# A change to a kernel

A Trainium2 kernel in raw Bass. Each change is traced through the code before it is run; then its result is given, and at the end why.

## The inputs

From the reference program:

~~~python
D_MODEL = 2048
BATCH = 1
SEQ = 512
DEPTH = 1
GRID_W = 64
CTX_LEN = 256
MLA_HEADS = 6
MLA_NOPE = 128
MLA_ROPE = 64
MLA_V = 128
MLA_Q_LORA = 512
MLA_KV_LORA = 256
ML_HEADS = 4
ML_DH = 192
ML_CHUNK = 64
ML_CONV = 3
NA_HEADS = 4
NA_DH = 128
NA_KR = 8
NA_KC = 16
D_FF = 256 * ((8 * D_MODEL // 3 + 255) // 256)
FFN_CONV = 3
ROPE_BASE = 10000.0
EPS = 1e-6
Q_BLOCK = 128
N_MOD = 6
MLA_W = MLA_HEADS * MLA_V
ML_W = ML_HEADS * ML_DH
NA_W = NA_HEADS * NA_DH
D_MIX = MLA_W + ML_W + NA_W
IN_SIZES = (MLA_Q_LORA, MLA_KV_LORA, MLA_ROPE, ML_W, ML_W, ML_W, ML_W, 2 * ML_HEADS, 2 * ML_HEADS, NA_W, NA_W, NA_W)
D_IN = sum(IN_SIZES)
IN_OFFSETS = tuple(sum(IN_SIZES[:i + 1]) for i in range(len(IN_SIZES) - 1))
kernel_name = 'hybrid_mla_mlstm_natten_convffn_dit'
_drawn_inputs = setup_inputs
def setup_inputs(seed: int = 0) -> dict:
    key = jax.random.key(seed)
    ks = jax.random.split(key, 25)
    f32 = jnp.float32
    L = DEPTH
    def nrm(i, shape, scale):
        return jax.random.normal(ks[i], shape, f32) * scale
    return {
        'x': nrm(0, (BATCH, SEQ, D_MODEL), 1.0),
        'c': nrm(1, (BATCH, D_MODEL), 1.0),
        'ctx': nrm(2, (BATCH, CTX_LEN, D_MODEL), 1.0),
        'c_ctx': nrm(3, (D_MODEL,), 1.0),
        'ada_w': nrm(4, (L, D_MODEL, N_MOD * D_MODEL), 0.5 * D_MODEL ** -0.5),
        'ada_b': nrm(5, (L, N_MOD * D_MODEL), 0.02),
        'norm1_g': 1.0 + nrm(6, (L, D_MODEL), 0.02),
        'norm2_g': 1.0 + nrm(7, (L, D_MODEL), 0.02),
        'w_in': nrm(8, (L, D_MODEL, D_IN), D_MODEL ** -0.5),
        'mla_q_norm': 1.0 + nrm(9, (L, MLA_Q_LORA), 0.02),
        'mla_kv_norm': 1.0 + nrm(10, (L, MLA_KV_LORA), 0.02),
        'mla_w_uq': nrm(11, (L, MLA_Q_LORA, MLA_HEADS * (MLA_NOPE + MLA_ROPE)), MLA_Q_LORA ** -0.5),
        'mla_w_uk': nrm(12, (L, MLA_KV_LORA, MLA_HEADS * MLA_NOPE), MLA_KV_LORA ** -0.5),
        'mla_w_uv': nrm(13, (L, MLA_KV_LORA, MLA_HEADS * MLA_V), MLA_KV_LORA ** -0.5),
        'ml_conv_w': nrm(14, (L, ML_CONV, 2 * ML_W), ML_CONV ** -0.5),
        'ml_conv_b': nrm(15, (L, 2 * ML_W), 0.02),
        'ml_i_bias': nrm(16, (L, 2, ML_HEADS), 0.1),
        'ml_f_bias': jnp.linspace(3.0, 6.0, ML_HEADS, dtype=f32) + nrm(17, (L, 2, ML_HEADS), 0.1),
        'na_rpb': nrm(18, (L, NA_HEADS, 2 * NA_KR - 1, 2 * NA_KC - 1), 0.1),
        'w_out': nrm(19, (L, D_MIX, D_MODEL), D_MIX ** -0.5),
        'ffn_w_up': nrm(20, (L, D_MODEL, 2 * D_FF), D_MODEL ** -0.5),
        'ffn_conv_w': nrm(21, (L, FFN_CONV, 2 * D_FF), FFN_CONV ** -0.5),
        'ffn_conv_b': nrm(22, (L, 2 * D_FF), 0.02),
        'ffn_w_down': nrm(23, (L, D_FF, D_MODEL), D_FF ** -0.5),
        'final_norm_g': 1.0 + nrm(24, (D_MODEL,), 0.02),
    }
def setup_inputs(seed=0):
    import zlib
    import numpy as np
    out = dict(_drawn_inputs(seed))
    spreads = {}
    factors = {'ctx': 3.367,
     'ada_b': 2.983,
     'norm1_g': 8.0,
     'norm2_g': 8.0,
     'mla_q_norm': 8.0,
     'mla_kv_norm': 8.0,
     'mla_w_uq': 3.843,
     'mla_w_uk': 4.146,
     'ml_conv_w': 2.955,
     'ml_conv_b': 64.0,
     'ml_i_bias': 28.896,
     'na_rpb': 8.0,
     'ffn_conv_b': 8.0,
     'final_norm_g': 8.212}
    for name, (base, spread) in spreads.items():
        noise = np.random.default_rng([zlib.crc32(name.encode()), seed]).standard_normal(out[name].shape)
        drawn = base * np.exp(spread * noise) if base else spread * noise
        out[name] = __import__('jax').numpy.asarray(drawn.astype(out[name].dtype))
    for name, factor in factors.items():
        out[name] = (out[name] * factor).astype(out[name].dtype)
    return out
~~~

## The kernel

This version passes the check below. Parts that the changes do not touch are left out, as marked.

~~~python
from contextlib import ExitStack
import concourse.bass as bass
from concourse import mybir
F32 = mybir.dt.float32
F32R = mybir.dt.float32r
ACT = mybir.ActivationFunctionType
ALU = mybir.AluOpType
AX_X = mybir.AxisListType.X
P = 128
DM, SEQ, CTX = 2048, 512, 256
TOK = SEQ + CTX
KT = DM // P
GRID_W = 64
ROWS = SEQ // GRID_W
MLA_H, NOPE, ROPE, MLA_V, Q_LORA, KV_LORA = 6, 128, 64, 128, 512, 256
# ... lines 16 to 57 left out
CONVS = [u for u, kind in enumerate(KINDS) if kind == "conv"]
VU = [u for u, kind in enumerate(KINDS) if kind == "value"]
# ... lines 60 to 68 left out
    def at(self, name, shape, offset, dt=F32):
# ... lines 70 to 80 left out
def build_program(nc, A, out):
    outer = ExitStack()
    with outer:
        def sb(name, shape, dt=F32, ctx=outer):
            return ctx.enter_context(nc.sbuf_tensor(name, shape, dt))
        def ps(name, shape, ctx):
            return ctx.enter_context(nc.psum_tensor(name, shape, F32))
        def sem(name):
            return outer.enter_context(nc.semaphore(name))
# ... lines 90 to 98 left out
        gfcol = sb("gfcol", [P, KT])
# ... lines 100 to 120 left out
        ends = stage_front(nc, A, sb, ps, front_sem, sem, proj, vtok, ones, eps, mod, bias_ada, g1col, g2col, gfcol, sc_ffn, lat)
        stage_mix(nc, A, sb, ps, sem, proj, vtok, mix, ones, eps, front, spent, ends, lat, early)
        stage_tail(nc, A, out, ground, ps, sem, ones, eps, mod, sc_ffn, gfcol, early)
def stage_front(nc, A, sb, ps, sem, pool_sem, proj, vtok, ones, eps, mod, bias_ada, g1col, g2col, gfcol, sc_ffn, lat):
# ... lines 125 to 129 left out
    with ExitStack() as ctx:
# ... lines 131 to 153 left out
        ssum, rstd = flat0[:, 0:TOK], flat0[:, TOK:2 * TOK]
# ... lines 155 to 170 left out
        rt = sem("n_root_done")
        rs = sem("n_rstd_done")
# ... lines 173 to 198 left out
        stored = [sem(f"i_stored{s}") for s in range(2)]
# ... lines 200 to 208 left out
        slot_free, done, last = [], [0, 0], [None, None]
        for e in range(NI):
# ... lines 211 to 213 left out
            else:
                done[e % 2] += 1
                last[e % 2] = (stored[e % 2], 16 * done[e % 2])
        ends += [(v_st, 16 * len(VU))] + [(stored[s], 16 * done[s]) for s in range(2)]
        with nc.Block() as block:
# ... lines 219 to 255 left out
            def _(pool):
# ... lines 257 to 261 left out
                pool.dma_start(gfcol[:, :], A["normf"]).then_inc(c_ld, 16)
# ... lines 263 to 283 left out
            def split_hi(act, u, s, i):
# ... lines 285 to 287 left out
                nc.scalar.activation(w_hi[s][:, :, :], raw[s][:, :, :], ACT.Copy).then_inc(hi_ok, 1)
            def store(act, e, slot, row, width):
                act.wait_ge(ev_ok, e + 1)
                act.dma_start(proj[bass.ds(row, P), 0:width], st[slot][:, 0:width]).then_inc(stored[slot], 16)
# ... lines 292 to 295 left out
            def take(act, u):
# ... lines 297 to 299 left out
                if KINDS[u] == "conv":
# ... lines 301 to 303 left out
                    nc.scalar.activation(st[slot][:, 0:w], pt[s][:, 0:w], ACT.Identity, bias=cw[:, c, 3:4],
                                         scale=cw[:, c, 1:2]).then_inc(mid_ok, 1)
                else:
                    nc.scalar.activation(st[slot][:, 0:w], pt[s][:, 0:w], ACT.Sigmoid if KINDS[u] == "gate" else ACT.Copy
                                         ).then_inc(ps_ok[s], 1)
            def give(act, u):
                s, slot, w = u % 2, (u + NF) % 2, width_of(u)
                if u - 1 in VU:
# ... lines 312 to 315 left out
                    nc.scalar.activation(vs[:, :, :].rearrange("p k c -> p (k c)"),
                                         px[:, 2 * (n % 2):2 * (n % 2) + 2, :].rearrange("p a c -> p (a c)")[:, 0:TOK],
                                         ACT.Copy).then_inc(vt_ok, 1)
# ... lines 319 to 327 left out
                act.dma_start(proj[row_at(u):row_at(u) + P, 0:w], st[slot][:, 0:w]).then_inc(stored[slot], 16)
            def first_out(act, e, n):
# ... lines 330 to 333 left out
                if e >= 2:
                    act.wait_ge(stored[e % 2], 16 * (e // 2))
                t = st[e % 2]
                if n < 2:
                    nc.scalar.activation(t[:, :], pt[n][:, 0:TOK], ACT.Copy).then_inc(ev_ok, 1)
                elif n < NFB:
                    nc.scalar.activation(t[:, 0:SEQ], px[:, n - 2, :], ACT.Copy).then_inc(half_ok, 1)
                    nc.scalar.activation(t[:, SEQ:TOK], pt[n - 2][:, TOK:1024], ACT.Copy).then_inc(ev_ok, 1)
                    act.wait_ge(half_ok, n - 1)
                else:
                    nc.scalar.activation(t[:, 0:SEQ], px[:, 2, :], ACT.Copy).then_inc(ev_ok, 1)
                store(act, e, e % 2, (n if n < NFB else NB) * P, TOK if n < NFB else SEQ)
            @block.scalar
            def _(act):
# ... lines 348 to 358 left out
                nc.scalar.activation(rstd[:, 0:SEQ], px[:, 0, :], ACT.Sqrt, bias=eps[:, 0:1],
                                     scale=1.0 / DM).then_inc(rt, 1)
                nc.scalar.activation(rstd[:, SEQ:TOK], px[:, 1, 0:CTX], ACT.Sqrt, bias=eps[:, 0:1],
                                     scale=1.0 / DM).then_inc(rt, 1)
                act.wait_ge(acc_ok, KT)
                for j in range(KT):
# ... lines 365 to 367 left out
                    nc.scalar.activation(st[j % 2][:, 0:2 * P], px[:, 3, 0:2 * P], ACT.Copy).then_inc(row_ok, 1)
# ... lines 369 to 371 left out
                    nc.scalar.activation(wf_hi[:, j % 3, :, :], wf[:, j % 3, :, :], ACT.Copy).then_inc(wfh, 1)
                    act.wait_ge(fl, 2 * (j + 1))
                    nc.scalar.activation(hn_hi[:, j, :], x32(j), ACT.Copy).then_inc(hh, 1)
                split_hi(act, 0, 0, 0)
                act.wait_ge(tr, KT)
                for e, n in enumerate(ORDER):
                    first_out(act, e, n)
                def ada_copy(r):
# ... lines 380 to 382 left out
                    nc.scalar.activation(rows_sb.rearrange("p (a c) -> p a c", a=2), px[:, 0:2, :],
                                         ACT.Copy).then_inc(rows_ok, 1)
                act.wait_ge(pro_mm, KT)
                split_hi(act, 1, 1, 0)
                for u in range(REST):
                    if u == REST - 1:
                        act.wait_ge(mod_ok, 2)
                        act.wait_ge(lat["q_ld"], 16)
                        for k in range(Q_LORA // P):
                            nc.scalar.activation(lat["qg"][:, k, :], lat["ql"][:, k, :], ACT.Copy, scale=lat["gq"][:, k:k + 1]
# ... lines 393 to 407 left out
            def ada_step(dve, k, g):
# ... lines 409 to 413 left out
                if isinstance(k, int) and k == 0:
                    nc.vector.tensor_scalar(acc[g], ada[g % 2], col, None, ALU.mult).then_inc(ada_ok, 1)
                else:
                    nc.vector.scalar_tensor_tensor(acc[g], ada[g % 2], col, acc[g], ALU.mult, ALU.add).then_inc(ada_ok, 1)
            @block.vector
            def _(dve):
# ... lines 420 to 426 left out
                dve.wait_ge(rt, 1)
                nc.vector.reciprocal(rstd[:, 0:SEQ], rstd[:, 0:SEQ]).then_inc(rs, 1)
                dve.wait_ge(rt, 2)
                nc.vector.reciprocal(rstd[:, SEQ:TOK], rstd[:, SEQ:TOK]).then_inc(rs, 1)
                dve.wait_ge(rs, 2)
                def normed(k):
                    nc.vector.tensor_tensor(x32(k), x32(k), rstd, ALU.mult).then_inc(xn, 1)
                normed(0)
                dve.wait_ge(c_ld, 128)
                for j in range(KT):
# ... lines 437 to 443 left out
                    nc.vector.tensor_scalar(scl[:, j, :], mod[:, KT + j, :], 1.0, g1col[:, j:j + 1], ALU.add,
                                            ALU.mult).then_inc(md, 1)
                    dve.wait_ge(md, 3 * j + 3)
                    dve.wait_ge(xn, j + 1)
                    for n, (a, b) in enumerate(((0, SEQ), (SEQ, TOK))):
                        nc.vector.tensor_scalar(x32(j, a, b), x32(j, a, b), scl[:, j, n:n + 1], mod[:, j, n:n + 1],
                                                ALU.mult, ALU.add).then_inc(fl, 1)
# ... lines 451 to 464 left out
                def outer_taps(u):
# ... lines 466 to 471 left out
                    for w in (0, 2):
                        for n, (a, b) in enumerate(spans):
                            to, frm = (slice(a + 1, b), slice(a, b - 1)) if w == 0 else (slice(a, b - 1), slice(a + 1, b))
                            y = st[slot][:, to]
                            ins = nc.vector.scalar_tensor_tensor(y, pt[s][:, frm], cw[:, c, w:w + 1], y, ALU.mult, ALU.add)
# ... lines 477 to 505 left out
                nc.vector.scalar_tensor_tensor(sc_ffn[:, :], mod[:, 4 * KT:5 * KT, 0], 1.0, g2col[:, :], ALU.add,
                                               ALU.mult).then_inc(mod_ok, 1)
# ... lines 508 to 513 left out
            def product(pe, i, s, both):
# ... lines 515 to 520 left out
                for k in range(KT):
                    for n, (w, x) in enumerate(((w_hi, hn_hi), (w_hi, hn_lo), (w_lo, hn_hi))):
# ... lines 523 to 527 left out
            def first_products(pe, k, part):
                pe.wait_ge(hl, k + 1)
                pe.wait_ge(wfl, k + 1)
                if k == 0:
                    pe.wait_ge(rt, 2)
                for e, t in tuple(enumerate(ORDER))[part]:
                    lat = pt[t][:, 0:SEQ] if t < 2 else px[:, t - 2, :]
                    for n, (w, x) in enumerate(((wf_hi, hn_hi), (wf_hi, hn_lo), (wf_lo, hn_hi))):
# ... lines 536 to 677 left out
def stage_mla(nc, A, arena, ps, sem, proj, ones, eps, ident, rqs, rows_st, front, spent, ends, ml, lat):
# ... lines 679 to 709 left out
    rt = sem("a_root_done")
    rs = sem("a_rstd_done")
# ... lines 712 to 733 left out
    with ExitStack() as c2:
# ... lines 735 to 737 left out
        with nc.Block() as block:
# ... lines 739 to 778 left out
            def _(act):
# ... lines 780 to 783 left out
                def read(j):
                    kind, n = JOBS[j]
                    act.wait_ge(up, j + 1)
                    if kind == "qn":
                        nc.scalar.activation(q_n[:, n, :], pj[j % 2][:, 0:SEQ], ACT.Copy).then_inc(ev[j % 2], 1)
                    elif kind == "kn":
                        nc.scalar.activation(k_n[:, n, :], pj[j % 2][:, 0:TOK], ACT.Copy).then_inc(ev[j % 2], 1)
                    else:
                        half = MLA_H * MLA_V // 2
                        nc.scalar.activation(v[:, n, :].rearrange("p (a c) -> p a c", a=2),
                                             pj[j % 2][:, :].rearrange("p (a c) -> p a c", a=2)[:, :, 0:half],
                                             ACT.Copy).then_inc(ev[j % 2], 1)
                for j, (kind, n) in enumerate(JOBS):
                    if j == 2:
                        act.wait_ge(ss_ok, 1)
                        nc.scalar.activation(rqs[:, :], sum_ps[0][:, 0:QT], ACT.Sqrt, bias=eps[:, 0:1],
                                             scale=1.0 / Q_LORA).then_inc(rt, 1)
                        act.wait_ge(ss_ok, 2)
                        nc.scalar.activation(rk[:, :], sum_ps[1][:, 0:TOK], ACT.Sqrt, bias=eps[:, 0:1],
                                             scale=1.0 / KV_LORA).then_inc(rt, 1)
                    if kind != "qr":
                        read(j)
                    if j == 2:
                        act.wait_ge(abs_ok, 1)
                        nc.scalar.activation(E, E, ACT.Exp, scale=-1.0).then_inc(exp_ok, 1)
# ... lines 809 to 811 left out
                    if (kind, n) == ("v", 0):
                        act.wait_ge(r_ld, 160)
                        act.wait_ge(m_ok, 1)
                        nc.scalar.activation(emr[0:4, :], M[0:4, CTX:TOK], ACT.Exp, scale=-1.0).then_inc(em_ok, 1)
                    if (kind, n) == ("v", 1):
                        nc.scalar.activation(emr[32:36, :], M[32:36, CTX:TOK][:, ::-1], ACT.Exp, scale=-1.0).then_inc(em_ok, 1)
            @block.vector
            def _(dve):
# ... lines 820 to 832 left out
                nc.vector.scalar_tensor_tensor(E, GF, -1.0, GF, ALU.mult, ALU.max).then_inc(abs_ok, 1)
                then(nc.vector.tensor_scalar(GI, GI, gb[:, 0:1], None, ALU.add))
                dve.wait_ge(rt, 1)
                nc.vector.reciprocal(rqs[:, :], rqs[:, :]).then_inc(rs, 1)
                dve.wait_ge(rs, 1)
                nc.vector.tensor_scalar(rqs[:, :], rqs[:, :], MLA_SCALE, None, ALU.mult).then_inc(rs, 1)
                dve.wait_ge(rt, 2)
                nc.vector.reciprocal(rk[:, :], rk[:, :]).then_inc(rs, 1)
                dve.wait_ge(rs, 3)
                dve.wait_ge(exp_ok, 1)
                nc.vector.tensor_scalar(U1, E, 1.0, None, ALU.add).then_inc(onep_ok, 1)
                for n in range(KK):
                    nc.vector.scalar_tensor_tensor(kl[:, n, :], kl[:, n, :], gk[:, n:n + 1], rk[:, :], ALU.mult,
                                                   ALU.mult).then_inc(nk_ok, 1)
# ... lines 847 to 849 left out
                then(nc.vector.reciprocal(M, M))
                then(nc.vector.tensor_tensor(L, L, E, ALU.mult))
                then(nc.vector.tensor_tensor(L, L, M, ALU.mult))
                then(nc.vector.scalar_tensor_tensor(E, U1, 0.0, E, ALU.is_equal, ALU.mult))
# ... lines 854 to 856 left out
                for i in range(PAIR):
                    j = MLA_H + i
                    dve.wait_ge(up, j + 1)
                    nc.vector.tensor_tensor(q_r[:, i, :], pj[j % 2][:, 0:SEQ], rope[:, 0, 0:SEQ], ALU.mult).then_inc(rp, 1)
                    nc.vector.tensor_tensor(t1[:, 0:SEQ], pj[j % 2][:, 512:512 + SEQ], rope[:, 1, 0:SEQ],
                                            ALU.mult).then_inc(ev[j % 2], 1)
# ... lines 863 to 866 left out
                nc.vector.tensor_tensor(k_r[:, :], kr[0][:, :], rope[:, 0, :], ALU.mult).then_inc(rp, 1)
                nc.vector.tensor_tensor(t1[:, :], kr[1][:, :], rope[:, 1, :], ALU.mult).then_inc(rp, 1)
# ... lines 869 to 879 left out
                then(nc.vector.tensor_tensor_scan(B, E, LS, 0.0, ALU.mult, ALU.add))
# ... lines 881 to 904 left out
            def _(pe):
                for j, (kind, n) in enumerate(JOBS):
# ... lines 907 to 955 left out
def stage_heads(nc, A, arena, ps, sem, proj, vtok, mix, ident, ones, rqs, rows_st, mla, ml, na, early):
    with ExitStack() as ctx:
        banks = ps("m_banks", [P, 8, SEQ], ctx)
        def bank(a, n=1):
# ... lines 960 to 985 left out
        with nc.Block() as block:
            @block.sync
            def _(sp):
# ... lines 989 to 1023 left out
                sp.wait_ge(one.stored[0], 16 * (MLA_H // 2))
                sp.wait_ge(one.stored[1], 16 * (MLA_H // 2))
# ... lines 1026 to 1028 left out
                sp.wait_ge(two.stored, 16 * ML_H)
# ... lines 1030 to 1089 left out
            def _(act):
                def head_out(h):
                    if h >= 2:
                        act.wait_ge(one.stored[h % 2], 16 * (h // 2))
                    nc.scalar.activation(one.o[h % 2][:, :], bank(6), ACT.Copy).then_inc(one.oe_ok, 1)
                    act.wait_ge(one.oe_ok, h + 1)
                    act.dma_start(mix[h * P:(h + 1) * P, :], one.o[h % 2][:, :]).then_inc(one.stored[h % 2], 16)
# ... lines 1097 to 1100 left out
                for n in range(2):
                    act.wait_ge(one.stored[n], 16 * (MLA_H // 2))
                def head_high(h):
                    if h == 0:
                        act.wait_ge(two.hg_ok, 2 * ML_H)
                    nc.scalar.activation(x_hi[:, LOADED + h, :], bank(2), ACT.Copy).then_inc(three.oe_ok, 1)
                def after(u):
                    if u == 10:
                        act.wait_ge(early["w_ld"], 16)
                        nc.scalar.activation(w_hi[:, :, :], w_raw[:, :, :], ACT.Copy).then_inc(early["hi_ok"], 1)
                    if u >= 11:
                        for k in range(3 * (u - 11), min(3 * (u - 11) + 3, LOADED)):
# ... lines 1113 to 1116 left out
                            nc.scalar.activation(x_hi[:, k, :], x_raw[:, k, :], ACT.Copy).then_inc(early["mh_ok"], 1)
# ... lines 1118 to 1120 left out
def softmax(nc, arena, at, sem, tag, heads, score, v, scale, bias, ident, lag, s_ps, t_ps, o_ps):
# ... lines 1122 to 1125 left out
    pn = [arena.at(f"{tag}_normed{n}", [P, TOK], at + 3072 * n) for n in range(lag)]
# ... lines 1127 to 1129 left out
    mx, nm, rsum, rinv = (arena.at(f"{tag}_{n}", [P, UNITS], at + 96 * i) for i, n in enumerate(("max", "negmax", "sum", "inv")))
# ... lines 1131 to 1148 left out
    f.stored = None if bias else [sem(f"{tag}_stored{n}") for n in range(2)]
    def tensor(pe, drain=None, after=None, ready=None):
# ... lines 1151 to 1159 left out
        for u in range(UNITS + lag):
# ... lines 1161 to 1170 left out
            if u >= lag:
# ... lines 1172 to 1176 left out
                for k in range(KEYT):
                    mm = nc.tensor.transpose(t_ps[:, k * P:(k + 1) * P], pn[w % lag][:, k * P:(k + 1) * P], ident[:, :])
# ... lines 1179 to 1182 left out
    def vector(dve, after=None, head_low=None):
# ... lines 1184 to 1190 left out
        def inverse(u):
            dve.wait_ge(e_ok, u + 1)
            nc.vector.reciprocal(rinv[:, u:u + 1], rsum[:, u:u + 1]).then_inc(r_ok, 1)
# ... lines 1194 to 1196 left out
        for u in range(UNITS + lag):
            if u < UNITS:
                dve.wait_ge(s_ok, u + 1)
                if bias:
                    if u >= 2:
                        dve.wait_ge(e_ok, u - 1)
                    nc.vector.scalar_tensor_tensor(sc[u % 2][:, 0:SEQ], s_ps[u % 2][:, 0:SEQ], scale,
                                                   bias(u // QT, u % QT), ALU.mult, ALU.add).then_inc(mx_ok, 1)
                    nc.vector.tensor_scalar(sc[u % 2][:, SEQ:TOK], s_ps[u % 2][:, SEQ:TOK], scale, None,
                                            ALU.mult).then_inc(b_ok, 1)
# ... lines 1207 to 1210 left out
                else:
                    nc.vector.tensor_reduce(mx[:, u:u + 1], s_ps[u % 2][:, 0:TOK], AX_X, ALU.max).then_inc(mx_ok, 1)
                    dve.wait_ge(mx_ok, u + 1)
                    nc.vector.tensor_scalar(nm[:, u:u + 1], mx[:, u:u + 1], scale(u % QT), -1.0, ALU.mult,
                                            ALU.mult).then_inc(nm_ok, 1)
# ... lines 1216 to 1228 left out
    def gpsimd(pool, after=None):
        for u in range(UNITS):
# ... lines 1231 to 1233 left out
            nc.gpsimd.tensor_scalar(pn[u % lag][:, :], pr[u % lag][:, :], rinv[:, u:u + 1], None, ALU.mult).then_inc(n_ok, 1)
            if after:
                after(u)
    def scalar(act, head_out, drain=None, after=None):
        def turned(w):
# ... lines 1239 to 1242 left out
            nc.scalar.activation(pT[h % 2][:, 0:4, t * P:(t + 1) * P],
                                 t_ps[:, 0:4 * P].rearrange("p (k q) -> p k q", q=P), ACT.Copy).then_inc(ta_ok, 1)
# ... lines 1245 to 1251 left out
        for u in range(UNITS + lag):
            if lag == 3 and u >= lag:
                turn_and_out(u)
            if u < UNITS:
# ... lines 1256 to 1258 left out
                src, k = (sc[u % 2][:, :], 1.0) if bias else (s_ps[u % 2][:, 0:TOK], scale(u % QT))
                nc.scalar.activation(pr[u % lag][:, :], src, ACT.Exp, bias=nm[:, u:u + 1], scale=k,
# ... lines 1261 to 1270 left out
def mlstm(nc, arena, sem, ml, bank, ident, ones):
# ... lines 1272 to 1308 left out
    stored = f.stored = sem("g_stored")
# ... lines 1310 to 1313 left out
        at = 0
# ... lines 1315 to 1322 left out
    def put(sp, h, mix):
        sp.wait_ge(hg_ok, 2 * (h + 1))
        r = MLA_H * MLA_V + h * ML_D
        sp.dma_start(mix[r:r + ML_D, :].rearrange("(a p) t -> p a t", p=HALF), ho[:, :, :]).then_inc(stored, 16)
    def added(pool, h):
        if h >= 1:
            pool.wait_ge(stored, 16 * h)
# ... lines 1330 to 1332 left out
    def gated(pool, h):
        for n in range(2):
            pool.wait_ge(ha_ok, 2 * h + n + 1)
            nc.gpsimd.tensor_tensor(ho[:, n, :], ho[:, n, :], og[:, 2 * h + n, :], ALU.mult).then_inc(hg_ok, 1)
# ... lines 1337 to 1366 left out
        at = 0
# ... lines 1368 to 1372 left out
    def scalar(act):
        def read_sums(h):
# ... lines 1375 to 1377 left out
            for d in range(2):
                for n in range(2):
                    nc.scalar.activation(num[:, 2 * d + n, :], o_ps[d][n], ACT.Copy).then_inc(oe_ok, 1)
# ... lines 1381 to 1386 left out
    def floors(dve, h):
# ... lines 1388 to 1390 left out
        for d in range(2):
# ... lines 1392 to 1394 left out
            nc.vector.scalar_tensor_tensor(dinv[DEN, d, :], num[DEN, 2 * d, :], -1.0, emb[DEN, ML_H * d + h, :],
                                           ALU.mult, ALU.max).then_inc(d_ok, 1)
# ... lines 1397 to 1399 left out
    def invert(dve, h, d):
        dve.wait_ge(d_ok, 4 * h + 3 + d)
        nc.vector.reciprocal(dinv[DEN, d, :], dinv[DEN, d, :]).then_inc(i_ok, 1)
    def invert_columns(dve):
        dve.wait_ge(cd_ok, 1)
        nc.vector.reciprocal(rcol[:, :], b_ps[:, 0:2 * QT]).then_inc(ci_ok, 1)
        dve.wait_ge(ci_ok, 1)
        for d in range(2):
            for t in range(QT):
                n = QT * d + t
                ins = nc.vector.tensor_scalar(dinv[:, d, t * P:(t + 1) * P], ident[:, :], rcol[:, n:n + 1], None, ALU.mult)
            ins.then_inc(i_ok, 1)
    def scaled(dve, h, d):
        dve.wait_ge(bc_ok, 2 * h + d + 1)
        dve.wait_ge(oe_ok, 4 * (h + 1))
        for n in range(2):
            a = num[0:HALF, 2 * d + n, :]
            nc.vector.tensor_tensor(a, a, b_ps[0:HALF, :], ALU.mult).then_inc(h_ok, 1)
    def vector(dve):
        def products(n):
# ... lines 1420 to 1422 left out
            if st >= QT:
                both = ring[s][:, :].rearrange("p (d t) -> p d t", d=2)
                nc.vector.scalar_tensor_tensor(both, s_ps[n % 3].unsqueeze(1).to_broadcast([P, 2, SEQ]), ML_SCALE,
                                               both, ALU.mult, ALU.mult).then_inc(a_ok, 1)
                return
            w1, w0 = lat_widths(st)
            for dst, frm in ((slice(0, w1), slice(0, w1)), (slice(w1, w1 + w0), slice(st * P, SEQ))):
                nc.vector.scalar_tensor_tensor(ring[s][:, dst], s_ps[n % 3][:, frm], ML_SCALE, ring[s][:, dst], ALU.mult,
                                               ALU.mult).then_inc(a_ok, 1)
        for n in range(UNITS):
            products(n)
            h, i = n // KEYT - 1, n % KEYT
            if h >= 0:
                if i == 0:
                    floors(dve, h)
                elif i < 3:
                    invert(dve, h, i - 1)
                elif i < 5:
                    scaled(dve, h, i - 3)
    def finish(dve, u):
# ... lines 1443 to 1447 left out
        elif u < 4:
            scaled(dve, h, u - 2)
# ... lines 1450 to 1508 left out
def stage_tail(nc, A, out, ground, ps, sem, ones, eps, mod, sc_ffn, gfcol, early):
# ... lines 1510 to 1515 left out
    with ExitStack() as ctx:
# ... lines 1517 to 1531 left out
        t4 = [ground.at(f"f_t4_{n}", [P, w, SEQ // 2], at) for n, (w, at) in enumerate(((2, 11776), (2, 208512), (4, 138880)))]
# ... lines 1533 to 1538 left out
        u_hi, u_lo, u_raw = ([[ground.at(f"f_u_{n}{b}_{j}", [P, SEQ], at + skip, kind) for j, at in enumerate(u_at[b])] for b in range(2)]
# ... lines 1540 to 1542 left out
        rstd = ssum[:, :]
# ... lines 1544 to 1547 left out
        pn = [ps(f"f_pn{n}", [P, SEQ], ctx) for n in range(2)]
# ... lines 1549 to 1554 left out
        rt = sem("f_root_done")
        rs = sem("f_rstd_done")
# ... lines 1557 to 1559 left out
        w_ld = [early["w_ld"], sem("f_w_loaded1")]
        hi_ok, lo_ok = early["hi_ok"], early["lo_ok"]
        mm_ok = sem("f_mm_done")
        mid_ok = sem("f_conv_middle")
        left_ok = sem("f_conv_left")
        ev_ok = sem("f_psum_read")
        gate_ok = sem("f_gate_silu")
        u_ok = sem("f_u_full")
# ... lines 1568 to 1573 stand in the diff
        th_ok = sem("f_form_hi_done")
        tl_ok = sem("f_form_lo_done")
        sd_ok = sem("f_shift_step_done")
        sl = [sem(f"f_block_loaded{n}") for n in range(2)]
        bs_ok = sem("f_block_summed")
        bh_ok = sem("f_block_hi_done")
        bl_ok = sem("f_block_lo_done")
        pq_ok = sem("f_part_done")
# ... lines 1582 to 1590 left out
        stored = sem("f_stored")
        F0 = KT
        HALF_T = SEQ // 2
        EARLY, LATE = slice(0, HALF_T), slice(HALF_T, SEQ)
        SUM_AT = 4
        def item(n):
            k, at = n % KT, EARLY if n < KT else LATE
            return k, at, h[:, k, at]
        bank = [[pt[0], pt[1], pb[0]], [pb[1], pf[0], pf[1]]]
# ... lines 1600 to 1620 left out
        def form(q, k):
            if q == 0:
                return x_hi[:, k, EARLY], x_lo[:, k, EARLY]
            if q in (1, 2):
                return t_hi[q - 1][:, k, :], t_lo[q - 1][:, k, :]
            if q == 3:
                return x_hi[:, HK + k, EARLY], x_lo[:, HK + k, EARLY]
            if q == 4:
                return t3[:, k, LATE], t3[:, k, EARLY]
            if q == 5:
                return x_hi[:, HK + k, LATE], x_lo[:, HK + k, LATE]
            return x_hi[:, k, LATE], x_lo[:, k, LATE]
# ... lines 1633 to 1640 left out
        with nc.Block() as block:
# ... lines 1642 to 1646 left out
            def _(sp):
# ... lines 1648 to 1701 left out
                sp.dma_start(h[:, 0:4, :], hd[:, 0:4, :]).then_inc(h_ld[0], 16)
                load_down(0, 2, 0)
                sp.wait_ge(u_first[2], 16 * (GT - 8))
                sp.dma_start(h[:, 4:KT, :], hd[:, 4:KT, :]).then_inc(h_ld[1], 16)
                put_u(last + PLAIN, 1)
                load_down(0, 3, 1)
                for g in range(GROUPS):
                    with sp.Fori(2 if g == 0 else 0, KT // 2) as m:
# ... lines 1710 to 1719 stand in the diff
                    pool.wait_ge(ev_ok, m + 1)
                    pool.dma_start(hd[:, m, :], h[:, m, :]).then_inc(h_st[max(0, m - KT + 3)], 16)
                def get_u(g, a, b, signal):
                    for j in range(a, b):
                        pool.dma_start(u_raw[g % 2][j][:, :], ud[GT * g + j, :, :]).then_inc(signal, 16)
                def kept(tiles):
                    for n in range(2):
                        pool.wait_ge(u_st[n], 16 * ((tiles + 1 - n) // 2))
# ... lines 1728 to 1732 left out
                get_u(0, 4, 8, u_first[1])
                pool.wait_ge(pq_ok, 7 * last + 6)
                get_u(0, 8, GT, u_first[2])
                kept(2 * GT)
                pool.wait_ge(pq_ok, 7 * PAIRS)
                get_u(1, 0, GT, u_ld[1])
                for g in range(2, GROUPS):
# ... lines 1740 to 1745 stand in the diff
                    act.wait_ge(mm_ok, t - 1)
                nc.scalar.activation(w_hi[s][:, 0:kt, :], raw[s][:, 0:kt, :], ACT.Copy).then_inc(hi_ok, 1)
            def square(act, t, n, m, s):
                act.wait_ge(ev_ok, t + 1)
                if positive(n - 1):
                    act.wait_ge(acc, n)
                nc.scalar.activation(sq[s], h[:, bass.ds(m, 1), :].rearrange("p a t -> p (a t)"),
# ... lines 1753 to 1757 left out
            def root(act, n, at):
                act.wait_ge(ss_ok, n)
                nc.scalar.activation(rstd[:, at], pn[(n - 1) % 2][:, 0:HALF_T], ACT.Sqrt, bias=eps[:, 0:1],
                                     scale=1.0 / DM).then_inc(rt, 1)
            def block_high(act, i, q, par, r):
# ... lines 1763 to 1772 left out
                nc.scalar.activation(slot_of(w_hi, q), source(par, q), ACT.Copy).then_inc(bh_ok, 1)
            def part_copy(act, i, q, par):
                act.wait_ge(pq_ok, 7 * i + q + 1)
                to, at, frm, turn = {0: (0, EARLY, 0, 1), 1: (1, LATE, 2, 2), 2: (0, LATE, 0, 1), 6: (1, EARLY, 0, 2)}[q]
                if positive(i) and q < 6:
                    act.wait_ge(cv_ok, 2 * (i - 1) + turn)
                nc.scalar.activation(c[to][:, at], bank[par][frm][:, 0:HALF_T], ACT.Copy).then_inc(ra_ok, 1)
            def block_middle(act, i, s):
# ... lines 1781 to 1788 left out
                nc.scalar.activation(y[s][:, :], c[s][:, :], ACT.Identity, bias=conv[:, col, 3:4].rearrange("p a b -> p (a b)"),
                                     scale=conv[:, col, 1:2].rearrange("p a b -> p (a b)")).then_inc(mid_ok, 1)
            def gate(act, done):
                act.wait_ge(*done)
                nc.scalar.activation(y[0][:, :], y[0][:, :], ACT.Silu).then_inc(gate_ok, 1)
            def u_high(act, g, j):
# ... lines 1795 to 1798 left out
                nc.scalar.activation(u_hi[g % 2][j][:, :], u_raw[g % 2][j][:, :], ACT.Copy).then_inc(uh_ok, 1)
            def form_high(act, q, k):
                if q == 1:
                    act.wait_ge(ts_ok, k + 1)
                    to, frm, shift = t_hi[0][:, k, :], h[:, k, LATE], None
                elif q == 2:
                    act.wait_ge(ts_ok, summed_by(2, k))
                    to, frm, shift = t_hi[1][:, k, :], h[:, HK + k, LATE], mod[:, 3 * KT + HK + k, 0:1]
                elif q == 4:
                    act.wait_ge(ts_ok, summed_by(4, k))
                    act.wait_ge(tl_ok, k + 1)
                    to, frm, shift = t3[:, k, LATE], h[:, k, EARLY], shd[:, k:k + 1]
                else:
                    act.wait_ge(ts_ok, summed_by(6, k))
                    to, frm, shift = x_hi[:, k, LATE], fourth(k), None
                if shift is None:
                    nc.scalar.activation(to, frm, ACT.Copy).then_inc(th_ok, 1)
# ... lines 1816 to 1821 left out
            def middle(act, n, s):
# ... lines 1823 to 1826 left out
                nc.scalar.activation(y[s][:, :], (pt if n else pf)[s][:, :], ACT.Identity, bias=conv[:, 2 * n + s, 3:4],
                                     scale=conv[:, 2 * n + s, 1:2]).then_inc(mid_ok, 1)
            @block.scalar
            def _(act):
                def out_pair(i):
                    split_hi(act, 2 * i + 1, 1, i, KT)
                    square(act, 2 * i, 2 * i, 2 * i, 0)
                    split_hi(act, 2 * i + 2, 0, i + 1, KT)
                    square(act, 2 * i + 1, 2 * i + 1, 2 * i + 1, 1)
                out_pair(0)
# ... lines 1837 to 1849 stand in the diff
                square_half(act, KT - 2, LATE, (ev_ok, KT - 1), KT - 2)
                for n in range(2, 8):
                    high(act, n)
                square_half(act, KT - 1, LATE, (ev_ok, KT), KT - 1)
                for n in range(8, 12):
                    high(act, n)
                root(act, 2, LATE)
                for n in range(12, KT):
# ... lines 1858 to 1860 left out
                nc.scalar.activation(w_hi[0][:, :, :], raw[0][:, :, :], ACT.Copy).then_inc(hi_ok, 1)
                act.wait_ge(mm_ok, F0)
                for n in range(KT, 2 * KT):
                    high(act, n)
                    if n == KT + HK:
                        act.wait_ge(w_ld[1], 16 * (KT // 2 + 2))
                        nc.scalar.activation(w_hi[1][:, :, :], raw[1][:, :, :], ACT.Copy).then_inc(hi_ok, 1)
# ... lines 1868 to 1913 left out
                def closing(i, par, r):
# ... lines 1915 to 1918 left out
                    else:
                        act.wait_ge(w_ld[0], 16 * (D0 // 2 + 1))
                        act.wait_ge(bl_ok, 7 * PAIRS)
                        nc.scalar.activation(down_hi[:, :, :], raw[0][:, 0:GT, :], ACT.Copy).then_inc(hi_ok, 1)
# ... lines 1923 to 1956 left out
                    else:
                        for m in range(KT // 2):
                            down_pair(m)
                            if m >= 1:
                                for j in range(2 * m - 2, min(2 * m, GT)):
                                    u_high(act, g + 1, j)
                split_hi(act, t + KT - 1, 1, i + KT // 2 - 1, GT)
                nc.scalar.activation(warm[:, :], eps[:, :], ACT.Sqrt)
# ... lines 1965 to 1973 stand in the diff
                    dve.wait_ge(mm_ok, t - 1)
                nc.vector.tensor_tensor(w_lo[s][:, 0:kt, :], raw[s][:, 0:kt, :], w_hi[s][:, 0:kt, :].bitcast(F32),
                                        ALU.subtract).then_inc(lo_ok, 1)
            def split_lo_into(dve, t, to, frm, high):
                dve.wait_ge(hi_ok, t)
                nc.vector.tensor_tensor(to[:, :, :], frm[:, :, :], high[:, :, :].bitcast(F32), ALU.subtract).then_inc(lo_ok, 1)
            def outer(dve, n, s):
# ... lines 1981 to 1983 left out
                nc.vector.scalar_tensor_tensor(y[s][:, 1:SEQ], src[:, 0:SEQ - 1], conv[:, 2 * n + s, 0:1], y[s][:, 1:SEQ],
                                               ALU.mult, ALU.add).then_inc(left_ok, 1)
                dve.wait_ge(left_ok, 2 * n + s + 1)
                nc.vector.scalar_tensor_tensor(y[s][:, 0:SEQ - 1], src[:, 1:SEQ], conv[:, 2 * n + s, 2:3], y[s][:, 0:SEQ - 1],
                                               ALU.mult, ALU.add).then_inc(ev_ok, 1)
            def block_outer(dve, i, s):
# ... lines 1990 to 1992 left out
                nc.vector.scalar_tensor_tensor(y[s][:, 1:SEQ], c[s][:, 0:SEQ - 1], conv[:, col, 0:1].rearrange(
                    "p a b -> p (a b)"), y[s][:, 1:SEQ], ALU.mult, ALU.add).then_inc(cl_ok, 1)
                dve.wait_ge(cl_ok, 2 * i + s + 1)
                nc.vector.scalar_tensor_tensor(y[s][:, 0:SEQ - 1], c[s][:, 1:SEQ], conv[:, col, 2:3].rearrange(
                    "p a b -> p (a b)"), y[s][:, 0:SEQ - 1], ALU.mult, ALU.add).then_inc(cv_ok, 1)
            def times(dve, n, par, stores, done):
                dve.wait_ge(gate_ok, n + 1)
                dve.wait_ge(*done)
                if positive(stores):
                    dve.wait_ge(u_st[par], 16 * stores)
                nc.vector.tensor_tensor(u_full[par][:, :], y[0][:, :], y[1][:, :], ALU.mult).then_inc(u_ok, 1)
# ... lines 2004 to 2007 left out
            def form_sum(dve, q, k):
                base, late, early, upper = h[:, k, LATE], h[:, HK + k, LATE], h[:, k, EARLY], h[:, HK + k, EARLY]
# ... lines 2010 to 2043 left out
            def part_add(dve, i, q, par):
                to, at, frm, copied = {3: (0, EARLY, 1, 1), 4: (1, LATE, 0, 2), 5: (0, LATE, 2, 3)}[q]
                dve.wait_ge(pq_ok, 7 * i + q + 1)
                dve.wait_ge(ra_ok, 4 * i + copied)
                nc.vector.tensor_tensor(c[to][:, at], bank[par][frm][:, 0:HALF_T], c[to][:, at], ALU.add).then_inc(rd_ok, 1)
            def form_low(dve, q, k):
                dve.wait_ge(th_ok, HK * {1: 0, 2: 1, 4: 2, 6: 3}[q] + k + 1)
                to, frm, high, shift = {
                    1: (t_lo[0][:, k, :], h[:, k, LATE], t_hi[0][:, k, :], None),
                    2: (t_lo[1][:, k, :], h[:, HK + k, LATE], t_hi[1][:, k, :], mod[:, 3 * KT + HK + k, 0:1]),
                    4: (t3[:, k, EARLY], h[:, k, EARLY], t3[:, k, LATE], shd[:, k:k + 1]),
                    6: (x_lo[:, k, LATE], fourth(k), x_hi[:, k, LATE], None)}[q]
                if shift is None:
# ... lines 2057 to 2059 left out
            def add(dve, t, m, s, group):
                dve.wait_ge(mm_ok, t + 1)
                ht = h[:, bass.ds(m, 1), :].rearrange("p a t -> p (a t)")
                nc.vector.scalar_tensor_tensor(ht, pt[s][:, :], mod[:, bass.ds(group * KT + m, 1), 0:1].rearrange(
                    "p a b -> p (a b)"), ht, ALU.mult, ALU.add).then_inc(ev_ok, 1)
# ... lines 2065 to 2068 left out
            def add_half(dve, m, at, done, group, read):
                dve.wait_ge(*done)
                src = (pt if at is EARLY else pb)[m % 2]
                nc.vector.scalar_tensor_tensor(h[:, m, at], src[:, 0:HALF_T], mod[:, group * KT + m, 0:1], h[:, m, at],
                                               ALU.mult, ALU.add).then_inc(read, 1)
# ... lines 2074 to 2077 left out
            def invert(dve, n, at):
                dve.wait_ge(rt, n)
                nc.vector.reciprocal(rstd[:, at], rstd[:, at]).then_inc(rs, 1)
                dve.wait_ge(rs, n)
            @block.vector
            def _(dve):
# ... lines 2084 to 2100 left out
                out_pair(1)
                dve.wait_ge(x_ld[1], 16)
                with dve.Fori(2, KT // 2 - 1) as i:
                    out_pair(i)
                def first_low(s):
                    dve.wait_ge(hi_ok, F0 + 1 + s)
                    nc.vector.tensor_tensor(first_lo[s][:, :, :], raw[s][:, :, :], first_hi[s][:, :, :].bitcast(F32),
                                            ALU.subtract).then_inc(lo_ok, 1)
# ... lines 2109 to 2119 stand in the diff
                        dve.wait_ge(h_st[max(0, n - KT + 3)], 16 if n else 16 * (KT - 2))
                    nc.vector.scalar_tensor_tensor(f, h[:, k, at], sc_ffn[:, k:k + 1], rstd[:, at],
                                                   ALU.mult, ALU.mult).then_inc(xn, 1)
                def low(n):
                    k, at, f = item(n)
                    dve.wait_ge(hh, n + 1)
                    nc.vector.scalar_tensor_tensor(x_lo[:, k, at], f, mod[:, 3 * KT + k, 0:1],
                                                   x_hi[:, k, at].bitcast(F32), ALU.add, ALU.subtract).then_inc(hl, 1)
                for n in range(2 * KT):
                    if n == 2:
                        add_half(dve, KT - 2, LATE, (mm_ok, KT - 1), 2, ev_ok)
                    if n == 4:
                        add_square_half(dve, KT - 2, LATE, KT + 1, KT + 1)
                    if n == 8:
                        add_half(dve, KT - 1, LATE, (mm_ok, KT), 2, ev_ok)
                    if n == 10:
                        add_square_half(dve, KT - 1, LATE, KT + 2, KT + 2)
                    if n == 14:
                        invert(dve, 2, LATE)
# ... lines 2139 to 2235 left out
                for g in range(GROUPS):
# ... lines 2237 to 2257 left out
                    else:
                        for m in range(KT // 2):
                            if g == 0 and m == 2:
                                dve.wait_ge(h_ld[1], 16)
                            down(m)
                            if m >= 1:
                                for j in range(2 * m - 2, min(2 * m, GT)):
# ... lines 2265 to 2271 stand in the diff
                add_square_half(dve, KT - 2, EARLY, 2 * KT + 1, 2 * KT + 2)
                add_half(dve, KT - 1, EARLY, (half_ok, 4), 5, read_ok)
                add_square_half(dve, KT - 1, EARLY, 2 * KT + 2, 2 * KT + 3)
                invert(dve, 3, EARLY)
                for n in range(2 * KT):
                    if n == 1:
                        add_half(dve, KT - 2, LATE, (mm_ok, t + KT - 1), 5, ev_ok)
                    if n == 3:
                        add_square_half(dve, KT - 2, LATE, 2 * KT + 3, 2 * KT + 4)
                    if n == 9:
                        add_half(dve, KT - 1, LATE, (mm_ok, t + KT), 5, ev_ok)
                    if n == 11:
# ... lines 2284 to 2290 stand in the diff
                    pe.wait_ge(*free)
                elif positive(t - 1):
                    pe.wait_ge(ev_ok, t - 1)
                a, b = tiles or (w_hi[s], w_lo[s])
                for k in ks:
                    if first and k < LOADED:
                        pe.wait_ge(ml_ok, k + 1)
                    if loaded and k in loaded:
                        pe.wait_ge(*loaded[k])
                    for n, (m, v) in enumerate(((a, v_hi), (a, v_lo), (b, v_hi))):
# ... lines 2301 to 2303 left out
            def product_low_last(pe, t, ks, v_hi, v_lo, free):
# ... lines 2305 to 2307 left out
                for k in ks:
                    for n, v in enumerate((v_hi, v_lo)):
# ... lines 2310 to 2314 left out
            def half_products(pe, t, ks, v_hi, v_lo, sums):
                def one(s, at, to, done, mid=None):
                    for k in ks:
                        if mid and k == SUM_AT:
                            mid()
                        for n, (w, v) in enumerate(((w_hi, v_hi), (w_hi, v_lo), (w_lo, v_hi))):
                            mm = nc.tensor.matmul(to[s][:, 0:HALF_T], w[s][:, k, :], v(k, at), start=(k == 0 and n == 0),
                                                  stop=(k == len(ks) - 1 and n == 2))
                    mm.then_inc(done, 1)
                for s in range(2):
                    pe.wait_ge(lo_ok, t + s + 1)
                    pe.wait_ge(ev_ok, t + s - 1)
                    one(s, EARLY, pt, half_ok)
                one(0, LATE, pb, mm_ok, sums)
                one(1, LATE, pb, mm_ok)
            def part(pe, i, q, par):
# ... lines 2331 to 2348 left out
                for k in range(HK):
                    high, low = form(q, k)
                    for n, (w, v) in enumerate(((a, high), (a, low), (b, high))):
                        mm = nc.tensor.matmul(to[:, 0:HALF_T], w[:, k, :], v, start=(q in (0, 1, 3) and k == 0 and n == 0),
                                              stop=(k == HK - 1 and n == 2), skip_group_check=True)
                mm.then_inc(pq_ok, 1)
            def sum_half(pe, n, at, summed):
                pe.wait_ge(acc, summed)
                nc.tensor.matmul(pn[(n - 1) % 2][:, 0:HALF_T], ones[:, :], ssum[:, at], start=True, stop=True).then_inc(ss_ok, 1)
            def first_pair(pe):
                for n in range(2 * KT):
                    k, at, _ = item(n)
                    if n == SUM_AT:
                        sum_half(pe, 2, LATE, KT + 3)
                    pe.wait_ge(hl, n + 1)
                    for s in range(2):
                        if n == 0:
                            pe.wait_ge(lo_ok, F0 + 1 + s)
                        for m, (w, v) in enumerate(((first_hi, x_hi), (first_hi, x_lo), (first_lo, x_hi))):
# ... lines 2368 to 2372 left out
            def _(pe):
# ... lines 2374 to 2383 left out
                half_products(pe, KT - 2, every, in_hi, in_lo, lambda: sum_half(pe, 1, EARLY, KT + 1))
# ... lines 2385 to 2414 left out
                half_products(pe, t + KT - 2, ks, hidden_hi, hidden_lo, lambda: sum_half(pe, 3, EARLY, 2 * KT + 4))
                sum_half(pe, 4, LATE, 2 * KT + 6)
def layouts(x, c, ctx, c_ctx, ada_w, ada_b, norm1_g, norm2_g, w_in, mla_q_norm, mla_kv_norm,
# ... lines 2418 to 2424 left out
    def at(col):
        if col is None:
# ... lines 2427 to 2488 left out
~~~

## The check

Each version is built for the chip and then run in the instruction-level simulator with its race detector on. The run must end, and the outputs must be finite and agree with the reference within bounds. A version can fail by a data race, a semaphore race, a deadlock, NaN or inf, wrong values, a read of memory that it has not written, or a refusal by the build. The simulator fills memory that was never written with NaN and refuses most reads of bytes that still belong to an earlier tile.

## Change 1, to the kernel above

~~~diff
--- before.py
+++ after.py
@@ -1568,6 +1568,10 @@
         uh_ok = sem("f_u_hi_done")
         ul_ok = sem("f_u_lo_done")
         fin = sem("f_final")
+        fp_ok = sem("f_final_gpsimd")
+        gs_ok = sem("f_gain_taken")
+        rc_ok = sem("f_rstd_copied")
+        BY_POOL = range(9, 14)
         h_st = [sem(f"f_h_stored{n}") for n in range(3)]
         u_first = [sem(f"f_u_first_loaded{n}") for n in range(3)]
         ts_ok = sem("f_form_summed")
@@ -1710,10 +1714,12 @@
                         for s in range(2):
                             load_down(g, 2 * m + s, s)
                 rows = out.rearrange("(k p) t -> p k t", p=P)
-                for a, b, at in ((0, 8, EARLY), (8, 16, EARLY), (0, 4, LATE), (4, 8, LATE), (8, 12, LATE), (12, 16, LATE)):
-                    sp.wait_ge(fin, b if at is EARLY else KT + b)
+                for a, b, at, done, count in ((0, 8, EARLY, fin, 8), (8, 16, EARLY, fin, KT), (0, 5, LATE, fin, KT + 5),
+                                              (9, 12, LATE, fp_ok, 3), (5, 9, LATE, fin, KT + 9), (12, 14, LATE, fp_ok, 5),
+                                              (14, 16, LATE, fin, KT + 11)):
+                    sp.wait_ge(done, count)
                     sp.dma_start(rows[:, a:b, at], h[:, a:b, at]).then_inc(stored, 16)
-                sp.wait_ge(stored, 96)
+                sp.wait_ge(stored, 112)
             @block.gpsimd
             def _(pool):
                 for m in range(KT):
@@ -1740,6 +1746,10 @@
                     kept((g + 1) * GT)
                     pool.wait_ge(mm_ok, D0 + KT * (g - 1))
                     get_u(g, 0, GT, u_ld[g % 2])
+                pool.wait_ge(rs, 4)
+                for n, k in enumerate(BY_POOL):
+                    pool.wait_ge(gs_ok, n + 1)
+                    nc.gpsimd.tensor_tensor(h[:, k, LATE], h[:, k, LATE], rstd[:, LATE], ALU.mult).then_inc(fp_ok, 1)
             def split_hi(act, t, s, i, kt):
                 act.wait_ge(w_ld[s], 16 * (i + 1))
                 if positive(t - 1):
@@ -1837,13 +1847,15 @@
                 with act.Fori(1, KT // 2 - 1) as i:
                     out_pair(i)
                 split_hi(act, KT - 1, 1, KT // 2 - 1, KT)
-                for s in range(2):
+                def first_high(s):
                     act.wait_ge(w_ld[s], 16 * (KT // 2 + 1))
                     nc.scalar.activation(first_hi[s][:, :, :], raw[s][:, :, :], ACT.Copy).then_inc(hi_ok, 1)
+                first_high(0)
                 nc.scalar.activation(warm[:, :], eps[:, :], ACT.Sqrt)
                 square_half(act, KT - 2, EARLY, (read_ok, 1), KT - 2)
                 square_half(act, KT - 1, EARLY, (read_ok, 2), KT - 1)
                 root(act, 1, EARLY)
+                first_high(1)
                 act.wait_ge(half_ok, 2)
                 high(act, 0)
                 high(act, 1)
@@ -1965,9 +1977,13 @@
                 square_half(act, KT - 2, EARLY, (read_ok, 3), 2 * KT + 1)
                 square_half(act, KT - 1, EARLY, (read_ok, 4), 2 * KT + 2)
                 root(act, 3, EARLY)
+                for k in BY_POOL:
+                    nc.scalar.activation(h[:, k, LATE], h[:, k, LATE], ACT.Copy, scale=gfcol[:, k:k + 1]).then_inc(gs_ok, 1)
                 square_half(act, KT - 2, LATE, (ev_ok, t + KT - 1), 2 * KT + 1)
                 square_half(act, KT - 1, LATE, (ev_ok, t + KT), 2 * KT + 2)
                 root(act, 4, LATE)
+                act.wait_ge(rs, 4)
+                nc.scalar.activation(pn[0][:, 0:HALF_T], rstd[:, LATE], ACT.Copy).then_inc(rc_ok, 1)
             def split_lo(dve, t, s, kt):
                 dve.wait_ge(hi_ok, t + 1)
                 if positive(t - 1):
@@ -2109,11 +2125,11 @@
                 split_lo(dve, KT - 1, 1, KT)
                 first_low(0)
                 add_half(dve, KT - 2, EARLY, (half_ok, 1), 2, read_ok)
-                first_low(1)
                 add_square_half(dve, KT - 2, EARLY, KT - 1, KT - 1)
                 add_half(dve, KT - 1, EARLY, (half_ok, 2), 2, read_ok)
                 add_square_half(dve, KT - 1, EARLY, KT, KT)
                 invert(dve, 1, EARLY)
+                first_low(1)
                 def normed(n):
                     k, at, f = item(n)
                     if n in (0, KT - 2, KT - 1):
@@ -2265,7 +2281,8 @@
                                     u_low(dve, g + 1, j)
                 def scaled(n):
                     k, at = item(n)[0:2]
-                    nc.vector.scalar_tensor_tensor(h[:, k, at], h[:, k, at], gfcol[:, k:k + 1], rstd[:, at],
+                    nc.vector.scalar_tensor_tensor(h[:, k, at], h[:, k, at], gfcol[:, k:k + 1],
+                                                   pn[0][:, 0:HALF_T] if n > KT else rstd[:, at],
                                                    ALU.mult, ALU.mult).then_inc(fin, 1)
                 split_lo(dve, t + KT - 1, 1, GT)
                 add_half(dve, KT - 2, EARLY, (half_ok, 3), 5, read_ok)
@@ -2284,7 +2301,10 @@
                         add_square_half(dve, KT - 1, LATE, 2 * KT + 4, 2 * KT + 5)
                     if n == KT:
                         invert(dve, 4, LATE)
-                    scaled(n)
+                    if n == KT + 1:
+                        dve.wait_ge(rc_ok, 1)
+                    if n - KT not in BY_POOL:
+                        scaled(n)
             def product(pe, t, s, ks, v_hi, v_lo, first=False, free=None, tiles=None, loaded=None):
                 pe.wait_ge(lo_ok, t + 1)
                 if free:
~~~

### Trace

1. The hunks, in order.
- New semaphores `fp_ok`, `gs_ok`, `rc_ok`; `BY_POOL` = 9..13.
- Sync: seven output stores instead of six, two gated on `fp_ok`; final wait 112.
- GpSimd: after `rs` >= 4, five `tensor_tensor` on `h[:, k, LATE]` with `rstd[:, LATE]`, gated by `gs_ok`.
- ScalarE: `first_high(1)` moves behind `root(act, 1, EARLY)`; touches `hi_ok`, `raw[1]`, `first_hi[1]`.
- ScalarE end: five in-place gain copies on `h[:, k, LATE]`; a copy of `rstd[:, LATE]` into `pn[0][:, 0:HALF_T]`.
- VectorE: `first_low(1)` moves behind `invert(dve, 1, EARLY)`; touches `lo_ok`, `first_lo[1]`.
- `scaled` reads `pn[0]` for n > 16.
- VectorE loop waits `rc_ok` at n = 17 and skips n = 25..29.

2. Counts of `fin`. KT = 16. For n = 0..15, n − 16 is negative, never in `BY_POOL`, so `fin` reaches 16 over the EARLY items. n = 16..24 (k = 0..8 LATE) bring it to 17..25; n = 30, 31 (k = 14, 15) to 26, 27. Store waits: 8 for k 0..7 EARLY, 16 for k 8..15, 21 for k 0..4 LATE, 25 for k 5..8, 27 for k 14, 15. `fp_ok` 3 covers k 9..11 and 5 covers k 12, 13. The LATE ranges 0–5, 5–9, 9–12, 12–14, 14–16 cover all 16. Seven DMAs × 16 = 112 matches. Each of `fin` and `fp_ok` has a single incrementing engine.

3. The gain copies on ScalarE, k = 9..13. They read and write `h[:, k, LATE]` with no wait of their own. Who wrote those bytes last? `add(dve, t, m, s, group)` writes `h[:, m, :]` and increments `ev_ok`. Does ScalarE know those adds are complete? `square` waits `act.wait_ge(ev_ok, t + 1)` before it reads `h[:, m]`. For the final norm `ssum` needs the squares of all 16 tiles, and only tiles 14, 15 go through `square_half`; the loop that squares tiles 0..13 of the last group is left out. A printed chain gives the order as well: `root(act, 3, EARLY)` waits `ss_ok` >= 3, which comes from `sum_half(pe, 3, ...)` inside `half_products`. There TensorE first waited `ev_ok` >= t + s − 1 with its t = t + 14 and s = 1, so `ev_ok` >= t + 14, meaning tiles 0..13 added. The adds are complete before the copies.

4. The same copies against ScalarE's earlier reads of `h[:, k, :]` by `square`. `sum_half(pe, 3, EARLY, 2 * KT + 4)` waits `acc` >= 36, raised by VectorE after it sums the squares, so `ss_ok` >= 3 lies behind the squares that feed that sum. The squares were taken on the unscaled `h`, so `rstd` is unchanged. The later `square_half` calls touch tiles 14, 15 only. TensorE's `half_products` reads `hidden_hi`, `hidden_lo`, and VectorE in this stretch touches EARLY items and tiles 14, 15 LATE, disjoint from k 9..13 LATE. `gfcol` was loaded in the front stage under `c_ld`; an activation with a `[P, 1]` scale appears legal on the scalar engine page.

5. GpSimd products. `pool.wait_ge(rs, 4)`: `invert` runs with n = 1, 2, 3, 4 and each raises `rs` by one, so 4 means the LATE reciprocal has finished. `gs_ok` >= n + 1 gives the gain copy of tile k. All operands are SBUF, as the Trainium skill page "GPSIMD Engine Reference" demands: `h` is a DMA target, and `ssum` is the moving operand of a matmul. The five products write disjoint tiles, so none reads what another wrote. Result: h·g·rstd, the same product as `scaled`. VectorE and ScalarE only read `rstd[:, LATE]` after `rs` = 4. Nothing is unordered here.

6. The copy into `pn[0]`. Who used that bank? `sum_half` writes `pn[(n - 1) % 2]`: n = 1, 3 write `pn[0]`, n = 2, 4 write `pn[1]`. ScalarE waited `ss_ok` >= 4 in `root(act, 4, LATE)`, and matmuls complete in program order, so the write of n = 3 is complete; `sum_half(pe, 4, ...)` is TensorE's last printed instruction and goes to `pn[1]`. The last reader is `root(act, 3, EARLY)` on the same engine. Is that read complete before the overwrite? VectorE waited `rt` >= 3 in `invert(dve, 3, EARLY)`, later raised `rs` to 4, and `act.wait_ge(rs, 4)` stands directly before the copy. The order is carried by semaphores. The write is fp32, since `ps` allocates F32.

7. VectorE reading `pn[0]`. n = 16 reads `rstd[:, LATE]` from SBUF after `dve.wait_ge(rs, n)` inside `invert`. n = 17 waits `rc_ok` >= 1 before its `scaled`, and all later n follow. The Trainium skill page "PSUM — Partial Sum Buffer" allows one tensor input from PSUM per VectorE instruction; `pn[0]` is the only one. Shape: `[P, 256]` on both sides. For n > 16 `at` is always LATE, and the copy holds the LATE reciprocal. After the copy no other engine touches that bank: a `[P, 512]` fp32 tile is 2 KiB per partition, one bank, and ScalarE has no instruction left.

8. Cycle at the end? ScalarE waits `rs` 4, which needs `rt` 4, raised by ScalarE earlier. VectorE waits `rc_ok` after its `invert` 4. GpSimd waits on both, Sync on `fp_ok`; nobody waits on Sync. Every wait is reachable.

9. The moved `first_high(1)`. No other `hi_ok` increment is printed between `first_high(0)` and it, so values stay 17 and 18. `first_low(1)` waits `hi_ok` >= F0 + 2 = 18. ScalarE reaches `first_high(1)` after `root(act, 1, EARLY)`, which needs `ss_ok` 1, which needs `acc` >= 17 from `add_square_half(dve, KT - 1, EARLY, ...)`. That call now precedes `first_low(1)` on VectorE, so no cycle forms; `half_products` needs `lo_ok` up to 16 only. `lo_ok` keeps its order, 17 then 18, and `first_pair` waits `lo_ok` >= F0 + 1 + s before reading `first_hi[s]`, `first_lo[s]`. The data wait `w_ld[s]` >= 144 stays inside the function. The earlier position had no wait that the later one lacks. The Sync reload of `raw[1]` and its guard are left out; ScalarE's and VectorE's new prerequisites (`half_ok` 1, 2, `acc`) do not involve a load after `w_ld[1]` = 144 on the printed lines.

10. Weighing. Counts agree, no cycle appears, operands are legal and the values are the same product. The riskiest new access is the in-place gain copy on `h[:, k, LATE]` without a wait of its own; it is closed by `act.wait_ge(ss_ok, n)` in `root(act, 3, EARLY)`. Next is the overwrite of `pn[0]`, closed by `act.wait_ge(rs, 4)`. The forecast is that this version passes.

Verdict before the run: it passes the check (chance of passing: 82 in 100).

### Result

The version passed the check.

## Why change 1 passed

A near version failed with a data race:

~~~text
PsumBankConflict: PSUM bank conflict (core 0): Activation READ(f_pn0) and the earlier DVE READ(f_pn0) both use PSUM bank 6, partitions 0-31, and nothing orders them: the earlier instruction is DVE instruction #1830 and engine Activation is only synchronized with DVE instructions through #1819.
[cut]
~~~

From that version to this one:

~~~diff
--- before.py
+++ after.py
@@ -1747,5 +1747,5 @@
                     pool.wait_ge(mm_ok, D0 + KT * (g - 1))
                     get_u(g, 0, GT, u_ld[g % 2])
-                pool.wait_ge(rc_ok, 1)
+                pool.wait_ge(rs, 4)
                 for n, k in enumerate(BY_POOL):
                     pool.wait_ge(gs_ok, n + 1)
@@ -1984,5 +1984,5 @@
                 root(act, 4, LATE)
                 act.wait_ge(rs, 4)
-                nc.scalar.activation(rstd[:, LATE], pn[0][:, 0:HALF_T], ACT.Copy).then_inc(rc_ok, 1)
+                nc.scalar.activation(pn[0][:, 0:HALF_T], rstd[:, LATE], ACT.Copy).then_inc(rc_ok, 1)
             def split_lo(dve, t, s, kt):
                 dve.wait_ge(hi_ok, t + 1)
@@ -2283,5 +2283,5 @@
                     k, at = item(n)[0:2]
                     nc.vector.scalar_tensor_tensor(h[:, k, at], h[:, k, at], gfcol[:, k:k + 1],
-                                                   pn[0][:, 0:HALF_T] if at is LATE else rstd[:, at],
+                                                   pn[0][:, 0:HALF_T] if n > KT else rstd[:, at],
                                                    ALU.mult, ALU.mult).then_inc(fin, 1)
                 split_lo(dve, t + KT - 1, 1, GT)
@@ -2301,7 +2301,7 @@
                         add_square_half(dve, KT - 1, LATE, 2 * KT + 4, 2 * KT + 5)
                     if n == KT:
-                        dve.wait_ge(rt, 4)
-                        nc.vector.reciprocal(pn[0][:, 0:HALF_T], rstd[:, LATE]).then_inc(rs, 1)
-                        dve.wait_ge(rs, 4)
+                        invert(dve, 4, LATE)
+                    if n == KT + 1:
+                        dve.wait_ge(rc_ok, 1)
                     if n - KT not in BY_POOL:
                         scaled(n)
~~~

The tight place is the bank of `pn[0]`, which ScalarE and VectorE both touch at the end. The rule comes from the Trainium skill page "PSUM — Partial Sum Buffer": two engines on one bank × quadrant at once collide, read against read included. The message applies the same rule.

In the near version VectorE wrote the reciprocal into `pn[0][:, 0:HALF_T]` and raised `rs` to 4. That count released two readers: ScalarE's copy from `pn[0]` into `rstd[:, LATE]`, and `scaled`, which read `pn[0]` whenever `at is LATE`, from n = 16. The message names "Activation READ(f_pn0)" and "DVE READ(f_pn0)" on bank 6 but no lines. The pair is likely that copy and a LATE `scaled` (#1830), with `act.wait_ge(rs, 4)` reaching only #1819.

This version turns the copy round. `invert(dve, 4, LATE)` stays in SBUF, and ScalarE writes `pn[0]` as its last instruction, raising `rc_ok`. `if n > KT` keeps n = 16 on `rstd[:, at]`, and `dve.wait_ge(rc_ok, 1)` at n = 17 precedes all ten VectorE reads of the bank (n = 17..24, 30, 31). Removing only that wait was not run; it would leave the write unordered against those reads.

On a chip. No chip run of this version is shown, and a pass in the simulator leaves that open.

The trace in hindsight. The forecast was right. Step 7 decided it: the `rc_ok` wait at n = 17, n = 16 still on SBUF, and no ScalarE instruction after the copy. Step 6 closed the write side with `act.wait_ge(rs, 4)`. Step 10 ranked the gain copy above `pn[0]`; the near version broke at `pn[0]`.

Steps that rested on left-out lines: 3 and 4 (the last group's squares, the sums behind `acc` >= 36, what `hidden_hi` and `hidden_lo` name), 5 (no other increment of `rs`), 9 (the body of `add_square_half`, the guard on the reload of `raw[1]`). The pass settles these for the simulator's check only.

To carry over. When a change places a value in PSUM for a second engine, list every engine's access to that bank, reads included, and find a semaphore between each cross-engine pair. One count that releases two readers orders both after the writer but not against each other.
